# Recurrent mixers, cross-attention and top-4 mixture of experts over 256 tokens

A Trainium2 kernel in raw Bass, and a series of changes to it. Each change is traced through the code, then its result is given.

The kernel runs a whole model block on one NeuronCore, with a separate program for each engine and hand-counted semaphores between them. Its last part routes 256 tokens to 4 of 32 experts and loops over `total` expert steps, a trip count that SP, ACT, DVE and PE each load from `steps_i`. In a step DVE builds selection matrices, PE gathers 64 token slots into `PS[7]`, runs the gate and up matmuls into `PS[4]` and `PS[5]`, transposes the activation and runs the down matmuls into `PS[6]`. ACT copies `PS[6]` to `y_e`, and four scatter matmuls add it into `PS[0]` to `PS[3]`, which already hold the gated expert biases. After the loop DVE adds those four banks to `X`.

## The inputs

The reference program's inputs, by name, type and shape:

~~~text
x: float32 [1, 256, 1024]
mem: float32 [1, 256, 1024]
norm_mix_g: float32 [1, 1024]
w_in: float32 [1, 1024, 2816]
conv_w: float32 [1, 4, 512]
conv_b: float32 [1, 512]
lru_wx: float32 [1, 8, 64, 64]
lru_bx: float32 [1, 512]
lru_wa: float32 [1, 8, 64, 64]
lru_ba: float32 [1, 512]
lru_lambda: float32 [1, 512]
rwkv_mu: float32 [1, 1792]
rwkv_w0: float32 [1, 512]
rwkv_w_up: float32 [1, 64, 512]
rwkv_a0: float32 [1, 512]
rwkv_a_up: float32 [1, 64, 512]
rwkv_g_up: float32 [1, 128, 512]
rwkv_k_k: float32 [1, 512]
rwkv_k_a: float32 [1, 512]
rwkv_r_k: float32 [1, 8, 64]
rwkv_lnx_g: float32 [1, 512]
rwkv_lnx_b: float32 [1, 512]
w_out: float32 [1, 1024, 1024]
norm_xa_g: float32 [1, 1024]
norm_mem_g: float32 [1, 1024]
xa_wq: float32 [1, 1024, 1024]
xa_wk: float32 [1, 1024, 1024]
xa_wv: float32 [1, 1024, 1024]
xa_wo: float32 [1, 1024, 1024]
norm_ffn_g: float32 [1, 1024]
w_router: float32 [1, 1024, 32]
b_router: float32 [1, 32]
w_gu: float32 [1, 32, 1024, 2048]
b_gu: float32 [1, 32, 2048]
w_dn: float32 [1, 32, 1024, 1024]
b_dn: float32 [1, 32, 1024]
final_norm_g: float32 [1024]
~~~

## The kernel

This version passes the check below. Parts that the changes do not touch are left out, as marked.

~~~python
from contextlib import ExitStack
import numpy as np
import concourse.bass as bass
from concourse import mybir
ALU = mybir.AluOpType
ACT = mybir.ActivationFunctionType
F32 = mybir.dt.float32
I32 = mybir.dt.int32
AX_X = mybir.AxisListType.X
P = 128
T, D = 256, 1024
TT = T // P
KT = D // P
LRU_W = RW = 512
CT = RW // P
IN_W = 2816
HEAD = 64
NH = RW // HEAD
CH = 64
NCH = T // CH
XH, XD = 4, 256
NE = 32
SLOTS = 64
ROUNDS = T // SLOTS
EPS, GN_EPS = 1e-6, 64e-5
ROOT_D, ROOT_HEAD = float(np.sqrt(D)), float(np.sqrt(HEAD))
DECAY = float(np.exp(-0.5))
LIMIT, ALPHA = 7.0, 1.702
UNIT = 1024
PARAM_ROWS = [("norm_mix_g", KT), ("norm_mem_g", KT), ("norm_xa_g", KT), ("norm_ffn_g", KT),
# ... lines 31 to 33 left out
COL, NPAR = {}, 0
# ... lines 35 to 37 left out
SHARED = {}
# ... lines 39 to 62 left out
def build(nc, a, out):
    with ExitStack() as ctx:
        def sb(name, shape, dt=F32):
            return ctx.enter_context(nc.sbuf_tensor(name, shape, dt))
        sems = {}
        def S(name):
            name = SHARED.get(name, (name, 0))[0]
            if name not in sems:
                sems[name] = ctx.enter_context(nc.semaphore(name))
            return sems[name]
        def at(name, n):
            return S(name), SHARED[name][1] + n if name in SHARED else n
        A = sb("A", [P, 24576])
        B = sb("B", [P, 8192])
        X = sb("X", [P, TT, D])
        HT = sb("HT", [P, KT, T])
        MT = sb("MT", [P, KT, T])
        VX = sb("VX", [P, 2048])
        YT = sb("YT", [P, KT, T])
        R = sb("R", [P, 2, UNIT])
# ... lines 83 to 90 left out
        M = sb("M", [P, 2560])
# ... lines 92 to 114 left out
        PS = [ctx.enter_context(nc.psum_tensor(f"PS{i}", [P, 512], F32)) for i in range(8)]
        def U(i, n=1):
            return A[:, i * UNIT:(i + n) * UNIT]
        def chan(ap):
            return ap.rearrange("p (c t) -> p c t", c=CT)
        def heads(ap):
            return ap.rearrange("p (j h k) -> p j h k", j=2, h=NH)
        def col(name, c=0):
            return par[:, COL[name] + c:COL[name] + c + 1]
# ... lines 124 to 127 left out
        WB = B[:, :].rearrange("p (c n) -> p c n", c=KT)
        WV = {"xl": (w_in_q[0], 0), "gl": (w_in_q[1], 512), "r": (w_in_q[2], 1024),
# ... lines 130 to 133 left out
        V = VX[:, :].rearrange("p (m d) -> p m d", m=2)
# ... lines 135 to 140 left out
        AR = U(3, 2).rearrange("p (w c t) -> p w c t", w=2, c=CT)
# ... lines 142 to 150 left out
        G = heads(R[:, 1, :])
# ... lines 152 to 154 left out
        XW, XU = heads(U(7)), heads(U(2))
        DI = U(9)[:, 0:512].rearrange("p (n c k) -> p n c k", n=2, c=CT)
        Mt = U(9)[:, 512:1024].rearrange("p (n c k) -> p n c k", n=2, c=CT)
        NS = U(0)[:, 0:768].rearrange("p (n c k) -> p n c k", n=3, c=CT)
        Q = U(1).rearrange("p (n c k) -> p n c k", n=NCH, c=CT)
# ... lines 160 to 167 left out
        def prob(u):
            return A_prob[:, u, :]
        def prob_t(h):
            return A_probt[:, h % 2]
# ... lines 172 to 180 left out
        self_ = yt_f[:, 256:384].rearrange("p (i s) -> p i s", i=TT)
        sel_t = yt_f[:, 512:768].rearrange("p (i t) -> p i t", i=TT)
        xg = yt_f[:, 1024:1536].rearrange("p (c s) -> p c s", c=KT)
        act_t = yt_f[:, 1536:2048].rearrange("p (f m) -> p f m", f=4)
        vx_f = VX[:, :]
        m_g, m_s, m_u, m_a = (vx_f[:, i * 512:(i + 1) * 512] for i in range(4))
        y_e = R[:, 0, 0:512]
        fin = R[:, :, :]
        dram = {k: (v[0] if k not in ("x", "mem", "final_norm_g") else v) for k, v in a.items()}
# ... lines 190 to 192 left out
        def _(sp):
            sp.dma_start(X[:], dram["x"][0].rearrange("(i p) d -> p i d", p=P)).then_inc(S("ld_x"), 16)
            def load_in(name):
                w, at = WV[name]
                n = w.shape[2]
                sp.dma_start(w, krows(dram["w_in"][:, at:at + n])).then_inc(S("ld_" + name), 16)
# ... lines 199 to 212 left out
            def load_gu(e, q):
                src = dram["w_gu"][e, q * 256:(q + 1) * 256, :].rearrange("(c p) n -> p c n", p=P)
                dst = A[:, q * 4096:(q + 1) * 4096].rearrange("p (c n) -> p c n", c=2)
                sp.dma_start(dst, src).then_inc(S(f"ld_gu{q}"), 16)
            def load_dn(e, q):
                src = dram["w_dn"][e, q * 512:(q + 1) * 512, :].rearrange("(c p) n -> p c n", p=P)
                dst = A[:, (4 + q) * 4096:(5 + q) * 4096].rearrange("p (c n) -> p c n", c=4)
                sp.dma_start(dst, src).then_inc(S(f"ld_dn{q}"), 16)
# ... lines 221 to 232 left out
            def load_expert(e, i):
                sp.wait_ge(*at("used_b", i))
                sp.dma_start(bgu, dram["b_gu"][bass.ds(e, 1), :].rearrange("p (w g n) -> p w g n", w=2, g=2)).then_inc(S("ld_bgu"), 16)
                for q in range(4):
                    sp.wait_ge(*at(f"used_gu{q}", i))
                    load_gu(e, q)
                for q in range(2):
                    sp.wait_ge(*at(f"used_dn{q}", i))
                    load_dn(e, q)
            with sp.Fori(1, NE) as i:
                load_expert(i, i)
            sp.wait_ge(*at("steps", 1))
            total = sp.value_load(steps_i[0:1, 0:1], min_val=NE, max_val=NE * ROUNDS)
            with sp.If(total > NE):
                with sp.Fori(NE, total) as i:
                    load_expert(i % NE, i)
            sp.wait_ge(*at("y_out", TT))
# ... lines 250 to 252 left out
        def _(pool):
            pg = nc.gpsimd
            n = [0]
            def c(ins):
                n[0] += 1
                ins.then_inc(S("consts"), 1)
                pool.wait_ge(*at("consts", n[0]))
            c(pg.memset(neg_half[:], -0.5))
            c(pg.memset(ident[:], 0.0))
            c(pg.affine_select(out=ident[:], in_=ident[:], compare_op=ALU.not_equal, fill=1.0, base=0,
                               pattern=[[-1, P]], channel_multiplier=1))
            pool.sem_inc(S("ident"), 1)
            for w in (wx_bd, wa_bd):
                pg.memset(w, 0.0).then_inc(S("bd_zero"), 1)
# ... lines 267 to 306 left out
            c(pg.iota(slot_no[:], pattern=[[0, 2], [1, SLOTS]], base=0, channel_multiplier=0,
                      allow_small_or_imprecise_dtypes=True))
            pool.sem_inc(S("consts_all"), 1)
            def inv_root(dst, ss, shift, name, half):
                c(pg.tensor_scalar(dst, ss, shift, None, ALU.add))
                pg.tensor_tensor(dst, dst, half, ALU.pow).then_inc(S(name), 1)
# ... lines 313 to 323 left out
        def _(act):
            ac = nc.scalar
            made = {}
            def done(ins, name):
                sem = S(name)
                made[sem.name] = made.get(sem.name, 0) + 1
                ins.then_inc(sem, 1)
                act.wait_ge(sem, made[sem.name])
# ... lines 332 to 373 left out
            def shift_a(name, dst, mu0):
                n = 2 if name == "lora" else CT
                for c in range(n):
                    act.wait_ge(*at("u_" + name, c + 1))
                    b = PS[4 + c]
                    done(ac.activation(dst[:, c, :], b[:, 0:T], ACT.Identity, scale=omu[:, mu0 + c:mu0 + c + 1]),
                         "sa_" + name)
# ... lines 381 to 420 left out
            def k_copy(lo, hi):
                for c in range(lo, hi):
                    act.wait_ge(*at("pe_k", c + 1))
                    done(ac.copy(HT[:, c, :], PS[6 + c % 2][:, 0:T]), "K")
            def v_copy(lo, hi):
                for q in range(lo, hi):
                    act.wait_ge(*at("pe_v", q + 1))
                    done(ac.copy(V[:, q // 2, (q % 2) * 512:(q % 2) * 512 + 512], PS[6 + q % 2][:, :]), "V")
# ... lines 429 to 434 left out
            def out_of(name, banks, dst, made_name):
                act.wait_ge(*at(name, 1))
                for j in range(2):
                    done(ac.copy(dst[:, j], PS[banks + j][:, :].rearrange("p (h k) -> p h k", h=NH)), made_name)
# ... lines 439 to 442 left out
            out_of("N8_ps", 2, N8, "N8")
            v_copy(2, 4)
            out_of("E_ps", 0, E, "E")
            out_of("YW_ps", 4, Y1[0], "Y1")
            out_of("E2t_ps", 4, E2t, "E2t")
            act.wait_ge(*at("Yuv_ps", 1))
            for j in range(2):
                for np_ in range(2):
                    s = slice(64 * np_, 64 * np_ + 64)
                    done(ac.copy(Yuv[s, j ^ np_], PS[2 + j][s, :].rearrange("p (h k) -> p h k", h=NH)), "Yuv")
            for n in (1, 2):
                act.wait_ge(*at("S_ps", n))
                done(ac.copy(St[64:128, n - 1], PS[1][64:128, 0:256].rearrange("p (c k) -> p c k", c=CT)), "St_a")
            act.wait_ge(*at("yT_ps", 2))
            done(ac.copy(YT[:, 6:8, :], PS[1][:, :].rearrange("p (c t) -> p c t", c=2)), "yT_a")
            def square(name, r):
                for i in range(TT):
                    act.wait_ge(*at(name, i * 2 + 2))
                    done(ac.activation(YT[:, 4 * i:4 * i + 4, :], X[:, i, :].rearrange("p (c t) -> p c t", c=4),
                                       ACT.Square, accum_out=st[:, 4 + 4 * r + i:5 + 4 * r + i]), f"ss_x{r}")
            act.wait_ge(*at("pe_wout", 4))
            square("x1", 1)
            def turned(ps_name, gain, made_name):
                act.wait_ge(*at(ps_name, 4))
                for c in (4, 5, 6, 7):
                    done(ac.activation(MT[:, c, :], PS[c // 2][:, (c % 2) * 256:(c % 2) * 256 + 256], ACT.Identity,
                                       scale=col(gain, c)), made_name)
            turned("t_x1", "norm_xa_g", "x1T_a")
            for c in range(1, KT, 2):
                act.wait_ge(*at("pe_q", c + 1))
                done(ac.activation(YT[:, c, :], PS[4 + c % 4][:, 0:T], ACT.Identity, scale=float(XD) ** -0.5), "q_a")
            for u in range(2 * XH):
                act.wait_ge(*at("nmax", u + 1))
                done(ac.activation(prob(u), PS[u % 4][:, 0:T], ACT.Exp, bias=ast[:, 1, u:u + 1],
                                   accum_out=ast[:, 2, u:u + 1]), "expd")
            for u in range(XH):
                act.wait_ge(*at("pT_ps", u + 1))
                done(ac.copy(prob_t(u)[:, 1], PS[4 + 2 * (u % 2) + 1][:, 0:T]), "pT_a")
            for u in range(XH):
                act.wait_ge(*at("o_ps", 2 * u + 2))
                done(ac.copy(YT[:, 2 * u + 1, :], PS[2 * (u % 2) + 1][:, 0:T]), "oT_a")
            act.wait_ge(*at("pe_wo", 4))
            square("x2", 2)
            turned("t_x2", "norm_ffn_g", "x2T_a")
            for i in range(TT):
                act.wait_ge(*at("nl", i + 1))
                done(ac.activation(rt[:, 1, i, :], rt[:, 0, i, :], ACT.Exp, bias=top[:, i, 7:8]), "r_exp")
            act.wait_ge(*at("steps", 1))
            total = act.value_load(steps_i[0:1, 0:1], min_val=NE, max_val=NE * ROUNDS)
            with act.Fori(0, total) as i:
                act.wait_ge(*at("gate_in", i + 1))
                ac.activation(m_s, m_g, ACT.Sigmoid, scale=ALPHA).then_inc(S("gate_sig"), 1)
                act.wait_ge(*at("used_dn1", i + 1))
                act.wait_ge(*at("scattered", i))
                ac.copy(y_e, PS[6][:, :]).then_inc(S("y_sb"), 1)
            for i in range(TT):
                act.wait_ge(*at("x3", 2 * i + 2))
                done(ac.activation(yt_f[:, 0:1024], X[:, i, :], ACT.Square, accum_out=st[:, 16 + i:17 + i]), "ss_x3")
        @block.vector
        def _(dve):
            v = nc.vector
            made = {}
            def done(ins, name="dve_step"):
                sem = S(name)
                made[sem.name] = made.get(sem.name, 0) + 1
                ins.then_inc(sem, 1)
                dve.wait_ge(sem, made[sem.name])
            done(v.memset(VX[:], 0.0), "xl_pads")
            dve.wait_ge(*at("rs_x", 1))
            for i in range(TT):
                done(v.tensor_scalar(xn[:, i, :], X[:, i, :],
                                     st[:, 2 + i:3 + i], ROOT_D, ALU.mult, ALU.mult), "xn")
            dve.wait_ge(*at("par_ps", 1))
            done(v.tensor_copy(par[:, 0:NPAR], PS[7][:, 0:NPAR]), "par")
            done(v.tensor_scalar(omu[:], par[:, COL["rwkv_mu"]:COL["rwkv_mu"] + 14], -1.0, 1.0, ALU.mult, ALU.add), "omu")
            lm = par[:, COL["lru_lambda"]:COL["lru_lambda"] + CT]
            done(v.tensor_scalar(lam[:, 4, :], lm, -1.0, None, ALU.mult))
            done(v.tensor_tensor(lam[:, 0, :], lam[:, 4, :], lm, ALU.max), "lam_abs")
            dve.wait_ge(*at("lam_e", 1))
            done(v.tensor_scalar(lam[:, 2, :], lam[:, 1, :], 1.0, None, ALU.add), "lam_w")
            done(v.tensor_scalar(lam[:, 5, :], lam[:, 2, :], -1.0, None, ALU.add))
            dve.wait_ge(*at("rs_mem", 1))
            for i in range(TT):
                done(v.tensor_scalar(mem[:, i, :], mem[:, i, :], st[:, 6 + i:7 + i], ROOT_D, ALU.mult, ALU.mult), "memn")
            dve.wait_ge(*at("t_x", 2))
            for c in range(4):
                done(v.tensor_scalar(HT[:, c, :], PS[c // 2][:, (c % 2) * 256:(c % 2) * 256 + 256],
                                     col("norm_mix_g", c), None, ALU.mult), "hT_v")
            dve.wait_ge(*at("t_mem", 2))
            for c in range(4):
                done(v.tensor_scalar(MT[:, c, :], PS[c // 2][:, (c % 2) * 256:(c % 2) * 256 + 256],
                                     col("norm_mem_g", c), None, ALU.mult), "mT_v")
            dve.wait_ge(*at("lam_ln", 1))
            done(v.tensor_scalar(lam[:, 0, :], lam[:, 5, :], 0.0, None, ALU.is_equal))
            done(v.tensor_tensor(lam[:, 5, :], lam[:, 5, :], lam[:, 0, :], ALU.add))
            done(v.reciprocal(lam[:, 5, :], lam[:, 5, :]))
            done(v.tensor_tensor(lam[:, 3, :], lam[:, 3, :], lam[:, 5, :], ALU.mult))
            done(v.tensor_tensor(lam[:, 3, :], lam[:, 3, :], lam[:, 0, :], ALU.add))
            done(v.tensor_tensor(lam[:, 3, :], lam[:, 3, :], lam[:, 1, :], ALU.mult))
            done(v.scalar_tensor_tensor(out=lam[:, 3, :], in0=lam[:, 4, :], scalar=0.0, in1=lam[:, 3, :],
                                        op0=ALU.max, op1=ALU.add))
            done(v.tensor_scalar(lam[:, 6, :], lam[:, 3, :], 8.0, None, ALU.mult), "lam_rate")
            done(v.tensor_scalar(lam[:, 7, :], lam[:, 3, :], -8.0, None, ALU.mult), "lam_rate")
# ... lines 546 to 554 left out
            def shift_v(name, dst, mu0):
                n = 2 if name == "lora" else CT
                for c in range(n):
                    dve.wait_ge(*at("sa_" + name, c + 1))
                    done(v.scalar_tensor_tensor(out=dst[:, c, 1:T], in0=PS[4 + c][:, 0:T - 1],
                                                scalar=col("rwkv_mu", mu0 + c), in1=dst[:, c, 1:T],
                                                op0=ALU.mult, op1=ALU.add), "sv_" + name)
# ... lines 562 to 632 left out
            def out_of(name, banks, dst, made_name, add=None):
                dve.wait_ge(*at(name, 1))
                for j in range(2):
                    src = PS[banks + j][:, :].rearrange("p (h k) -> p h k", h=NH)
                    if add is None:
                        done(v.tensor_copy(dst[:, j], src), made_name)
                    else:
                        done(v.tensor_tensor(dst[:, j], src, add[:, j], ALU.add), made_name)
# ... lines 641 to 698 left out
            def add_to_x(ps_name, made_name):
                for u in range(4):
                    dve.wait_ge(*at(ps_name, u + 1))
                    i, h = u // 2, u % 2
                    xs = X[:, i, h * 512:(h + 1) * 512]
                    done(v.tensor_tensor(xs, PS[4 + u][:, :], xs, ALU.add), made_name)
            def norm_rows(r, made_name, dst):
                for i in range(TT):
                    dve.wait_ge(S(f"rs_x{r}"), i + 1)
                    at_ = 6 + 4 * r + i
                    done(v.tensor_scalar(dst[:, i, :], X[:, i, :], st[:, at_:at_ + 1], ROOT_D, ALU.mult, ALU.mult), made_name)
            def turned(ps_name, gain, made_name):
                dve.wait_ge(*at(ps_name, 2))
                for c in range(4):
                    done(v.tensor_scalar(MT[:, c, :], PS[c // 2][:, (c % 2) * 256:(c % 2) * 256 + 256],
                                         col(gain, c), None, ALU.mult), made_name)
            add_to_x("pe_wout", "x1")
            norm_rows(1, "x1n", xm)
            turned("t_x1", "norm_xa_g", "x1T_v")
            for c in range(0, KT, 2):
                dve.wait_ge(*at("pe_q", c + 1))
                done(v.tensor_scalar(YT[:, c, :], PS[4 + c % 4][:, 0:T], float(XD) ** -0.5, None, ALU.mult), "q_v")
            def row_max(u):
                dve.wait_ge(*at("sc_ps", u + 1))
                done(v.tensor_reduce(ast[:, 0, u:u + 1], PS[u % 4][:, 0:T], AX_X, ALU.max))
                done(v.tensor_scalar(ast[:, 1, u:u + 1], ast[:, 0, u:u + 1], -1.0, None, ALU.mult), "nmax")
            def normed(u):
                dve.wait_ge(*at("expd", u + 1))
                done(v.reciprocal(ast[:, 3, u:u + 1], ast[:, 2, u:u + 1]))
                done(v.tensor_scalar(prob(u), prob(u), ast[:, 3, u:u + 1], None, ALU.mult), "prob")
            for u in range(2 * XH + 1):
                if u < 2 * XH:
                    row_max(u)
                if u >= 1:
                    normed(u - 1)
            for u in range(XH):
                dve.wait_ge(*at("pT_ps", u + 1))
                done(v.tensor_copy(prob_t(u)[:, 0], PS[4 + 2 * (u % 2)][:, 0:T]), "pT_v")
            for u in range(XH):
                dve.wait_ge(*at("o_ps", 2 * u + 1))
                done(v.tensor_copy(YT[:, 2 * u, :], PS[2 * (u % 2)][:, 0:T]), "oT_v")
            add_to_x("pe_wo", "x2")
            norm_rows(2, "x2n", x3n)
            turned("t_x2", "norm_ffn_g", "x2T_v")
            for i in range(TT):
                dve.wait_ge(*at("rl_ps", i + 1))
                done(v.tensor_tensor(rt[:, 0, i, :], PS[4 + i][:, 0:NE], b_rt[:], ALU.add))
                done(v.max(top[:, i, :], rt[:, 0, i, :]))
                thr = top[:, i, 3:4]
                done(v.tensor_scalar(rt[:, 2, i, :], rt[:, 0, i, :], thr, None, ALU.is_gt))
                done(v.tensor_scalar(rt[:, 3, i, :], rt[:, 0, i, :], thr, None, ALU.is_equal))
                done(v.tensor_reduce(cnt[:, i:i + 1], rt[:, 2, i, :], AX_X, ALU.add))
                done(v.tensor_scalar(cnt[:, i:i + 1], cnt[:, i:i + 1], -1.0, 4.0, ALU.mult, ALU.add))
                done(v.tensor_tensor_scan(rt[:, 4, i, :], ones[:, 0:NE], rt[:, 3, i, :], 0.0, ALU.mult, ALU.add))
                done(v.tensor_scalar(rt[:, 4, i, :], rt[:, 4, i, :], cnt[:, i:i + 1], None, ALU.is_le))
                done(v.tensor_tensor(rt[:, 3, i, :], rt[:, 3, i, :], rt[:, 4, i, :], ALU.mult))
                done(v.tensor_tensor(rt[:, 5, i, :], rt[:, 2, i, :], rt[:, 3, i, :], ALU.add), "picked")
                done(v.tensor_scalar(top[:, i, 7:8], top[:, i, 0:1], -1.0, None, ALU.mult), "nl")
            for i in range(TT):
                dve.wait_ge(*at("r_exp", i + 1))
                done(v.tensor_tensor(rt[:, 1, i, :], rt[:, 1, i, :], rt[:, 5, i, :], ALU.mult))
                done(v.tensor_reduce(cnt[:, 2 + i:3 + i], rt[:, 1, i, :], AX_X, ALU.add))
                done(v.reciprocal(cnt[:, 2 + i:3 + i], cnt[:, 2 + i:3 + i]))
                done(v.tensor_scalar(gate[:, i, :], rt[:, 1, i, :], cnt[:, 2 + i:3 + i], None, ALU.mult), "gate")
            dve.wait_ge(*at("rank_ps", 3))
            for i in range(TT):
                done(v.scalar_tensor_tensor(out=key[:, i, :], in0=PS[6][:, i * NE:(i + 1) * NE], scalar=1.0,
                                            in1=rt[:, 5, i, :], op0=ALU.add, op1=ALU.mult))
            done(v.tensor_scalar(key[:], key[:], -1.0, None, ALU.add), "key")
            done(v.tensor_reduce(cnt[:, 4:5], PS[6][:, 2 * NE:3 * NE], AX_X, ALU.max))
            done(v.tensor_scalar(cnt[:, 5:6], cnt[:, 4:5], float(SLOTS), None, ALU.is_gt))
            for r in range(2, ROUNDS):
                done(v.scalar_tensor_tensor(out=cnt[:, 5:6], in0=cnt[:, 4:5], scalar=float(r * SLOTS),
                                            in1=cnt[:, 5:6], op0=ALU.is_gt, op1=ALU.add))
            done(v.tensor_scalar(cnt[:, 5:6], cnt[:, 5:6], float(NE), float(NE), ALU.mult, ALU.add))
            done(v.tensor_copy(steps_i[:], cnt[:, 5:6]), "steps_v")
            dve.wait_ge(*at("gt_ps", 2))
            done(v.tensor_copy(gate_t[:], PS[7][0:NE, 0:T]), "gate_t")
            dve.sem_inc(S("steps"), 1)
            total = dve.value_load(steps_i[0:1, 0:1], min_val=NE, max_val=NE * ROUNDS)
            gcol = par[:, COL["norm_ffn_g"]:COL["norm_ffn_g"] + KT].unsqueeze(2).broadcast_to([P, KT, SLOTS])
            with dve.Fori(0, total) as i:
                e = i % NE
                dve.wait_ge(*at("turned", i))
                for t in range(TT):
                    k_e = key[:, t, bass.ds(e, 1)]
                    v.tensor_scalar(self_[:, t, :], slot_no[:, 0, :], k_e, None, ALU.is_equal).then_inc(S("selected"), 1)
                    v.tensor_scalar(sel[:, t], slot_no[:], k_e, gate[:, t, bass.ds(e, 1)], ALU.is_equal,
                                    ALU.mult).then_inc(S("selected"), 1)
                dve.wait_ge(*at("selected", 4 * i + 4))
                for t in range(TT):
                    k_e = key[:, t, bass.ds(e, 1)]
                    v.tensor_scalar(k_e, k_e, float(SLOTS), None, ALU.subtract).then_inc(S("key_moved"), 1)
                dve.wait_ge(*at("gathered", i + 1))
                v.tensor_tensor(xg, PS[7][:, :].rearrange("p (c s) -> p c s", c=KT), gcol, ALU.mult).then_inc(S("xg"), 1)
                dve.wait_ge(*at("turned", i + 1))
                v.tensor_copy(sel_t, PS[7][:, 0:256].rearrange("p (i t) -> p i t", i=TT)).then_inc(S("sel_t"), 1)
                dve.wait_ge(*at("used_gu3", i + 1))
                v.tensor_scalar(m_g, PS[4][:, :], LIMIT, None, ALU.min).then_inc(S("gate_in"), 1)
                v.tensor_scalar(m_u, PS[5][:, :], LIMIT, -LIMIT, ALU.min, ALU.max).then_inc(S("up_in"), 1)
                dve.wait_ge(*at("up_in", i + 1))
                v.scalar_tensor_tensor(out=m_a, in0=m_u, scalar=1.0, in1=m_g, op0=ALU.add, op1=ALU.mult).then_inc(S("up_gate"), 1)
                dve.wait_ge(*at("up_gate", i + 1))
                dve.wait_ge(*at("gate_sig", i + 1))
                v.tensor_tensor(m_a, m_a, m_s, ALU.mult).then_inc(S("act_sb"), 1)
                dve.wait_ge(*at("act_ps", i + 1))
                v.tensor_copy(act_t, PS[6][:, :].rearrange("p (f m) -> p f m", f=4)).then_inc(S("act_t"), 1)
                dve.wait_ge(*at("key_moved", 2 * i + 2))
            dve.wait_ge(*at("scattered", total))
            for u in range(4):
                i, h = u // 2, u % 2
                xs = X[:, i, h * 512:(h + 1) * 512]
                done(v.tensor_tensor(xs, PS[u][:, :], xs, ALU.add), "x3")
            dve.wait_ge(*at("ld_fing", 16))
            for i in range(TT):
                dve.wait_ge(S("rs_x3"), i + 1)
                done(v.tensor_scalar(X[:, i, :], X[:, i, :], st[:, 18 + i:19 + i], ROOT_D, ALU.mult, ALU.mult))
                done(v.tensor_tensor(fin[:, i, :], X[:, i, :], fin_g, ALU.mult), "y_out")
        @block.tensor
        def _(pe):
            mm, tr = nc.tensor.matmul, nc.tensor.transpose
            def turn(src, name, banks=0):
                for q in range(4):
                    for c in (2 * q, 2 * q + 1):
                        for i in range(TT):
                            x = tr(PS[q][:, (c % 2) * 256 + i * P:(c % 2) * 256 + i * P + P],
                                   src[:, i, c * P:(c + 1) * P], ident[:])
                    x.then_inc(S(name), 1)
            pe.wait_ge(*at("ident", 1))
            pe.wait_ge(*at("ld_par", 16 * len(PARAM_ROWS)))
            tr(PS[7][:, 0:NPAR], par_rows[0:NPAR, :], ident[0:NPAR, 0:NPAR]).then_inc(S("par_ps"), 1)
            pe.wait_ge(*at("xn", 2))
            turn(xn, "t_x")
            pe.wait_ge(*at("memn", 2))
            pe.wait_ge(*at("hT_v", 4))
            pe.wait_ge(*at("hT_a", 4))
            turn(mem, "t_mem")
            def u_tiles(name, lo, hi, free):
                w, _ = WV[name]
                pe.wait_ge(*at("ld_" + name, 16))
                for c in range(lo, hi):
                    if free:
                        pe.wait_ge(*at(free, c + 1))
                    for k in range(KT):
                        x = mm(PS[4 + c][:, 0:T], w[:, k, c * P:(c + 1) * P], HT[:, k, :], start=(k == 0), stop=(k == KT - 1))
                    x.then_inc(S("u_" + name), 1)
            pe.wait_ge(*at("par", 1))
            u_tiles("xl", 0, CT, None)
            u_tiles("gl", 0, CT, "xl")
            u_tiles("r", 0, CT, "gelu")
            u_tiles("k", 0, CT, "sv_r")
            pe.wait_ge(*at("ld_lruw", 64))
            pe.wait_ge(*at("mT_a", 4))
            pe.wait_ge(*at("mT_v", 4))
            for c in range(CT):
                pe.wait_ge(*at("conv", 4 * c + 4))
                mm(PS[c][:, 0:T], wx_bd[:, c, :], xc[:, c, :], start=True, stop=True)
                mm(PS[c][:, T:2 * T], wa_bd[:, c, :], xc[:, c, :], start=True, stop=True).then_inc(S("lru_gates"), 1)
            u_tiles("lora", 0, 2, "sv_k")
            pe.wait_ge(*at("sv_k", 4))
# ... lines 859 to 863 left out
            for c in range(CT):
                for h in range(2):
                    x = mm(PS[2 * h + c // 2][:, (c % 2) * T:(c % 2) * T + T], wa_up[64 * h:64 * h + 64, c * P:(c + 1) * P],
                           lora[64 * h:64 * h + 64, 0, :], start=True, stop=True)
            x.then_inc(S("z_a"), 1)
            pe.wait_ge(*at("sv_v", CT))
            for i in range(TT):
                mm(PS[4 + i][:, :], lora[:, 1, i * P:(i + 1) * P], g_up[:], start=True, stop=True).then_inc(S("g_ps"), 1)
            def k_tile(c):
                if c == 0:
                    pe.wait_ge(*at("ld_wk", 16))
                    pe.wait_ge(*at("sv_v", CT))
                if c >= 2:
                    pe.wait_ge(*at("K", c - 1))
                for k in range(KT):
                    x = mm(PS[6 + c % 2][:, 0:T], WB[:, k, c * P:(c + 1) * P], MT[:, k, :], start=(k == 0), stop=(k == KT - 1))
                x.then_inc(S("pe_k"), 1)
            def v_part(q):
                m, h = q // 2, q % 2
                if q == 0:
                    pe.wait_ge(*at("ld_wv", 16))
                    pe.wait_ge(*at("K", KT))
                if q >= 2:
                    pe.wait_ge(*at("V", q - 1))
                for k in range(KT):
                    x = mm(PS[6 + q % 2][:, :], MT[:, k, m * P:(m + 1) * P], WB[:, k, h * 512:(h + 1) * 512],
                           start=(k == 0), stop=(k == KT - 1))
                x.then_inc(S("pe_v"), 1)
# ... lines 892 to 894 left out
            for c in range(2):
                mm(PS[c][:, :], head_ones[:], U(1)[:, c * 512:(c + 1) * 512], start=True, stop=True).then_inc(S("kk_ss"), 1)
            for c in range(KT):
                k_tile(c)
            def to_tokens(src, banks):
                for i in range(TT):
                    for c in range(CT):
                        x = tr(PS[banks + i][:, c * P:(c + 1) * P], src[:, c, i * P:(i + 1) * P], ident[:])
                    x.then_inc(S("tok_ps"), 1)
# ... lines 904 to 917 left out
            for i in range(TT):
                for c in range(CT):
                    x = mm(PS[2][:, i * NH + 2 * c:i * NH + 2 * c + 2], rkk[:, c, i * P:(i + 1) * P],
                           head_ones[:, 0:P:64], start=True, stop=True)
            x.then_inc(S("bonus_ps"), 1)
            for q in range(4):
# ... lines 924 to 932 left out
                for np_ in range(2):
                    t0 = (2 * i + np_) * CH
                    for c in range(CT):
                        for hp in range(2):
                            h = slice(64 * hp, 64 * hp + 64)
                            x = mm(PS[2 + 2 * (q % 2) + hp][64 * np_:64 * np_ + 64, c * 128:(c + 1) * 128].rearrange("p (w k) -> p w k", w=2),
                                   src[h, c, t0:t0 + CH], AR[h, :, c, t0:t0 + CH], start=True, stop=True)
                            if np_ == 1 and c == CT - 1:
                                x.then_inc(S("st_ps"), 1)
            pe.wait_ge(*at("tok_v", 4))
            for i in range(TT):
                if i == 1:
                    pe.wait_ge(*at("st", 6))
                for np_ in range(2):
                    t0 = (2 * i + np_) * CH
                    for c in range(CT):
                        for hp in range(2):
                            h = slice(64 * hp, 64 * hp + 64)
                            x = mm(PS[2 * i + hp][64 * np_:64 * np_ + 64, c * 64:(c + 1) * 64],
                                   AR[h, 0, c, t0:t0 + CH], bt_c[h, c, t0:t0 + CH], start=True, stop=True)
                            if np_ == 1 and c == CT - 1:
                                x.then_inc(S("n_ps"), 1)
            def product(bank, name, *terms):
                for flip in range(2):
                    for h in range(NH):
                        for np_ in range(2):
                            j = np_ ^ flip
                            rows = slice(64 * np_, 64 * np_ + 64)
                            for n, (l, r) in enumerate(terms):
                                x = mm(PS[bank + j][rows, h * 64:(h + 1) * 64], l(rows, np_, j)[:, h], r(rows, np_, j)[:, h],
                                       start=(n == 0), stop=(n == len(terms) - 1))
                x.then_inc(S(name), 1)
# ... lines 965 to 1032 left out
            for n in (1, 2):
# ... lines 1034 to 1037 left out
                for c in range(CT):
                    for hp in range(2):
                        h = slice(64 * hp, 64 * hp + 64)
                        o = PS[hp][h, c * 64:(c + 1) * 64]
                        mm(o, ident[h, h], NS[h, n, c, :], start=True, stop=False)
                        x = mm(o, Mt[h, n - 1, c, :], prev[h, c, :], start=False, stop=True)
                x.then_inc(S("S_ps"), 1)
            pe.wait_ge(*at("Q", 3))
            pe.wait_ge(*at("St_a", 2))
            pe.wait_ge(*at("St_v", 2))
            for i in range(TT):
                if i == 1:
                    pe.wait_ge(*at("Yuv", 4))
                for c in range(CT):
                    for np_ in range(2):
# ... lines 1053 to 1056 left out
                        for hp in range(2):
                            h = slice(64 * hp, 64 * hp + 64)
                            x = mm(PS[4 - 2 * i + hp][64 * np_:64 * np_ + 64, c * 64:(c + 1) * 64],
                                   Q[h, n, c, :], state[h, c, :], start=True, stop=True)
                x.then_inc(S("Ys_ps"), 1)
            pe.wait_ge(*at("y_rwkv", 1))
# ... lines 1063 to 1068 left out
            def project(src, w, name):
                for u in range(4):
                    i, h = u // 2, u % 2
                    for k in range(KT):
                        x = mm(PS[4 + u][:, :], src[:, k, i * P:(i + 1) * P], w[:, k, h * 512:(h + 1) * 512],
                               start=(k == 0), stop=(k == KT - 1))
                    x.then_inc(S(name), 1)
# ... lines 1076 to 1101 left out
            def turn_prob(h):
                pe.wait_ge(*at("prob", 2 * h + 2))
                if h >= 2:
                    pe.wait_ge(*at("pT_a", h - 1))
                    pe.wait_ge(*at("pT_v", h - 1))
                for m in range(2):
                    for i in range(TT):
                        x = tr(PS[4 + 2 * (h % 2) + m][:, i * P:(i + 1) * P], prob(2 * h + i)[:, m * P:(m + 1) * P], ident[:])
                x.then_inc(S("pT_ps"), 1)
            def head_out(h):
                pe.wait_ge(*at("pT_a", h + 1))
                pe.wait_ge(*at("pT_v", h + 1))
                if h == 0:
                    pe.wait_ge(*at("expd", 2 * XH))
                if h >= 2:
                    pe.wait_ge(*at("oT_a", h - 1))
                    pe.wait_ge(*at("oT_v", h - 1))
                for d in range(2):
                    for m in range(2):
                        x = mm(PS[2 * (h % 2) + d][:, 0:T], V[:, m, (2 * h + d) * P:(2 * h + d + 1) * P], prob_t(h)[:, m],
                               start=(m == 0), stop=(m == 1))
                    x.then_inc(S("o_ps"), 1)
            turn_prob(0)
            turn_prob(1)
            head_out(0)
            head_out(1)
            turn_prob(2)
            turn_prob(3)
            head_out(2)
            head_out(3)
            pe.wait_ge(*at("oT_a", 4))
            pe.wait_ge(*at("oT_v", 4))
            pe.wait_ge(*at("ld_wo2", 16))
            project(YT, WB, "pe_wo")
            pe.wait_ge(*at("x2n", 2))
            turn(x3n, "t_x2")
            pe.wait_ge(*at("x2T_a", 4))
            pe.wait_ge(*at("x2T_v", 4))
            pe.wait_ge(*at("ld_late", 64))
            for i in range(TT):
                for k in range(KT):
                    x = mm(PS[4 + i][:, 0:NE], MT[:, k, i * P:(i + 1) * P], w_rt[:, k, :], start=(k == 0), stop=(k == KT - 1))
                x.then_inc(S("rl_ps"), 1)
            pe.wait_ge(*at("picked", 2))
            m0, m1 = rt[:, 5, 0, :], rt[:, 5, 1, :]
            mm(PS[6][:, 0:NE], before[:], m0, start=True, stop=True).then_inc(S("rank_ps"), 1)
            mm(PS[6][:, NE:2 * NE], ones[:], m0, start=True, stop=False)
            mm(PS[6][:, NE:2 * NE], before[:], m1, start=False, stop=True).then_inc(S("rank_ps"), 1)
            mm(PS[6][:, 2 * NE:3 * NE], ones[:], m0, start=True, stop=False)
            mm(PS[6][:, 2 * NE:3 * NE], ones[:], m1, start=False, stop=True).then_inc(S("rank_ps"), 1)
            pe.wait_ge(*at("gate", 2))
            for i in range(TT):
                tr(PS[7][0:NE, i * P:(i + 1) * P], gate[:, i, :], ident[:]).then_inc(S("gt_ps"), 1)
            pe.wait_ge(*at("gate_t", 1))
            pe.wait_ge(*at("ld_bdn", 16))
            for u in range(4):
                mm(PS[u][:, :], gate_t[:, (u // 2) * P:(u // 2) * P + P], bdn[:, (u % 2) * 512:(u % 2) * 512 + 512],
                   start=True, stop=True)
            pe.wait_ge(*at("steps", 1))
            total = pe.value_load(steps_i[0:1, 0:1], min_val=NE, max_val=NE * ROUNDS)
            with pe.Fori(0, total) as i:
                pe.wait_ge(*at("selected", 4 * i + 4))
                pe.wait_ge(*at("sel_t", i))
                for c in range(KT):
                    for t in range(TT):
                        x = mm(PS[7][:, c * SLOTS:(c + 1) * SLOTS], x3n[:, t, c * P:(c + 1) * P], self_[:, t, :],
                               start=(t == 0), stop=(t == TT - 1))
                x.then_inc(S("gathered"), 1)
                pe.wait_ge(*at("ld_bgu", 16 * (i + 1)))
                pe.wait_ge(*at("act_sb", i))
                for w in range(2):
                    for g in range(2):
                        x = mm(PS[4 + w][64 * g:64 * g + 64, :], ones[0:1, 0:SLOTS], bgu[:, w, g, :], start=True, stop=False)
                x.then_inc(S("used_b"), 1)
                pe.wait_ge(*at("xg", i + 1))
                for q in range(4):
                    pe.wait_ge(*at(f"ld_gu{q}", 16 * (i + 1)))
                    for c in range(2):
                        for w in range(2):
                            for g in range(2):
                                x = mm(PS[4 + w][64 * g:64 * g + 64, :], xg[:, 2 * q + c, :], gu[q][:, c, w, g, :],
                                       start=False, stop=(q == 3 and c == 1))
                    x.then_inc(S(f"used_gu{q}"), 1)
                for t in range(TT):
                    x = tr(PS[7][:, t * P:(t + 1) * P], sel[:, t].rearrange("p w s -> p (w s)"), ident[:])
                x.then_inc(S("turned"), 1)
                pe.wait_ge(*at("act_sb", i + 1))
                pe.wait_ge(*at("y_sb", i))
                for f in range(4):
                    x = tr(PS[6][:, f * P:(f + 1) * P], m_a[:, f * P:(f + 1) * P], ident[:])
                x.then_inc(S("act_ps"), 1)
                pe.wait_ge(*at("act_t", i + 1))
                for q in range(2):
                    pe.wait_ge(*at(f"ld_dn{q}", 16 * (i + 1)))
                    for c in range(4):
                        for g in range(2):
                            x = mm(PS[6][64 * g:64 * g + 64, :], act_t[:, c, 64 * q:64 * q + 64], dn[q][:, c, g, :],
                                   start=(q == 0 and c == 0), stop=(q == 1 and c == 3))
                    x.then_inc(S(f"used_dn{q}"), 1)
                pe.wait_ge(*at("y_sb", i + 1))
                pe.wait_ge(*at("sel_t", i + 1))
                for t in range(TT):
                    for g in range(2):
                        h = slice(64 * g, 64 * g + 64)
                        x = mm(PS[2 * t + g][:, :], sel_t[h, t, :], y_e[h, :], start=False, stop=True,
                               skip_group_check=True)
                x.then_inc(S("scattered"), 1)
_NAMES = ['x', 'mem', 'norm_mix_g', 'w_in', 'conv_w', 'conv_b', 'lru_wx', 'lru_bx', 'lru_wa', 'lru_ba',
          'lru_lambda', 'rwkv_mu', 'rwkv_w0', 'rwkv_w_up', 'rwkv_a0', 'rwkv_a_up', 'rwkv_g_up', 'rwkv_k_k',
          'rwkv_k_a', 'rwkv_r_k', 'rwkv_lnx_g', 'rwkv_lnx_b', 'w_out', 'norm_xa_g', 'norm_mem_g', 'xa_wq',
          'xa_wk', 'xa_wv', 'xa_wo', 'norm_ffn_g', 'w_router', 'b_router', 'w_gu', 'b_gu', 'w_dn', 'b_dn',
          'final_norm_g']
def kernel(**inputs):
    import numpy as _np
    import concourse.bacc as _bacc
    from concourse import mybir as _mybir
    from concourse.bass_utils import run_bass_kernel_spmd as _run
    nc = _bacc.Bacc("TRN2", target_bir_lowering=False, num_devices=1)
    arrays, aps = {}, {}
    for name in _NAMES:
        arr = _np.ascontiguousarray(inputs[name])
        arrays[f"in_{name}"] = arr
        aps[name] = nc.dram_tensor(f"in_{name}", arr.shape, _mybir.dt.from_np(arr.dtype), kind="ExternalInput").ap()
    out = nc.dram_tensor("out", (1, T, D), _mybir.dt.float32, kind="ExternalOutput").ap()
    build(nc, aps, out)
    r = _run(nc, [arrays], core_ids=[0])
    return r.results[0]["out"]
~~~

## The check

Each version is built for the chip and then run in the instruction-level simulator with its race detector on. The run must end, and the outputs must be finite and agree with the reference within bounds. A version can fail by a data race (a PSUM bank conflict among them), a semaphore race, a deadlock, NaN or inf, wrong values, a read of memory that it has not written, or a refusal by the build. The simulator fills memory that was never written with NaN and refuses most reads of bytes that still belong to an earlier tile.

## Change 1, to the kernel above

~~~diff
--- before.py
+++ after.py
@@ -489,6 +489,7 @@
                 done(ac.activation(rt[:, 1, i, :], rt[:, 0, i, :], ACT.Exp, bias=top[:, i, 7:8]), "r_exp")
             act.wait_ge(*at("steps", 1))
             total = act.value_load(steps_i[0:1, 0:1], min_val=NE, max_val=NE * ROUNDS)
+            act.sem_inc(S("y_sb"), 1)
             with act.Fori(0, total) as i:
                 act.wait_ge(*at("gate_in", i + 1))
                 ac.activation(m_s, m_g, ACT.Sigmoid, scale=ALPHA).then_inc(S("gate_sig"), 1)
@@ -776,10 +777,12 @@
             done(v.tensor_copy(gate_t[:], PS[7][0:NE, 0:T]), "gate_t")
             dve.sem_inc(S("steps"), 1)
             total = dve.value_load(steps_i[0:1, 0:1], min_val=NE, max_val=NE * ROUNDS)
+            dve.sem_inc(S("sel_t"), 1)
+            dve.sem_inc(S("act_sb"), 1)
             gcol = par[:, COL["norm_ffn_g"]:COL["norm_ffn_g"] + KT].unsqueeze(2).broadcast_to([P, KT, SLOTS])
             with dve.Fori(0, total) as i:
                 e = i % NE
-                dve.wait_ge(*at("turned", i))
+                dve.wait_ge(*at("turned", i + 1))
                 for t in range(TT):
                     k_e = key[:, t, bass.ds(e, 1)]
                     v.tensor_scalar(self_[:, t, :], slot_no[:, 0, :], k_e, None, ALU.is_equal).then_inc(S("selected"), 1)
@@ -791,7 +794,7 @@
                     v.tensor_scalar(k_e, k_e, float(SLOTS), None, ALU.subtract).then_inc(S("key_moved"), 1)
                 dve.wait_ge(*at("gathered", i + 1))
                 v.tensor_tensor(xg, PS[7][:, :].rearrange("p (c s) -> p c s", c=KT), gcol, ALU.mult).then_inc(S("xg"), 1)
-                dve.wait_ge(*at("turned", i + 1))
+                dve.wait_ge(*at("turned", i + 2))
                 v.tensor_copy(sel_t, PS[7][:, 0:256].rearrange("p (i t) -> p i t", i=TT)).then_inc(S("sel_t"), 1)
                 dve.wait_ge(*at("used_gu3", i + 1))
                 v.tensor_scalar(m_g, PS[4][:, :], LIMIT, None, ALU.min).then_inc(S("gate_in"), 1)
@@ -804,7 +807,7 @@
                 dve.wait_ge(*at("act_ps", i + 1))
                 v.tensor_copy(act_t, PS[6][:, :].rearrange("p (f m) -> p f m", f=4)).then_inc(S("act_t"), 1)
                 dve.wait_ge(*at("key_moved", 2 * i + 2))
-            dve.wait_ge(*at("scattered", total))
+            dve.wait_ge(*at("scattered", total + 1))
             for u in range(4):
                 i, h = u // 2, u % 2
                 xs = X[:, i, h * 512:(h + 1) * 512]
@@ -1159,16 +1162,18 @@
                    start=True, stop=True)
             pe.wait_ge(*at("steps", 1))
             total = pe.value_load(steps_i[0:1, 0:1], min_val=NE, max_val=NE * ROUNDS)
+            pe.sem_inc(S("scattered"), 1)
+            pe.sem_inc(S("turned"), 1)
             with pe.Fori(0, total) as i:
                 pe.wait_ge(*at("selected", 4 * i + 4))
-                pe.wait_ge(*at("sel_t", i))
+                pe.wait_ge(*at("sel_t", i + 1))
                 for c in range(KT):
                     for t in range(TT):
                         x = mm(PS[7][:, c * SLOTS:(c + 1) * SLOTS], x3n[:, t, c * P:(c + 1) * P], self_[:, t, :],
                                start=(t == 0), stop=(t == TT - 1))
                 x.then_inc(S("gathered"), 1)
                 pe.wait_ge(*at("ld_bgu", 16 * (i + 1)))
-                pe.wait_ge(*at("act_sb", i))
+                pe.wait_ge(*at("act_sb", i + 1))
                 for w in range(2):
                     for g in range(2):
                         x = mm(PS[4 + w][64 * g:64 * g + 64, :], ones[0:1, 0:SLOTS], bgu[:, w, g, :], start=True, stop=False)
@@ -1185,8 +1190,8 @@
                 for t in range(TT):
                     x = tr(PS[7][:, t * P:(t + 1) * P], sel[:, t].rearrange("p w s -> p (w s)"), ident[:])
                 x.then_inc(S("turned"), 1)
-                pe.wait_ge(*at("act_sb", i + 1))
-                pe.wait_ge(*at("y_sb", i))
+                pe.wait_ge(*at("act_sb", i + 2))
+                pe.wait_ge(*at("y_sb", i + 1))
                 for f in range(4):
                     x = tr(PS[6][:, f * P:(f + 1) * P], m_a[:, f * P:(f + 1) * P], ident[:])
                 x.then_inc(S("act_ps"), 1)
@@ -1198,8 +1203,8 @@
                             x = mm(PS[6][64 * g:64 * g + 64, :], act_t[:, c, 64 * q:64 * q + 64], dn[q][:, c, g, :],
                                    start=(q == 0 and c == 0), stop=(q == 1 and c == 3))
                     x.then_inc(S(f"used_dn{q}"), 1)
-                pe.wait_ge(*at("y_sb", i + 1))
-                pe.wait_ge(*at("sel_t", i + 1))
+                pe.wait_ge(*at("y_sb", i + 2))
+                pe.wait_ge(*at("sel_t", i + 2))
                 for t in range(TT):
                     for g in range(2):
                         h = slice(64 * g, 64 * g + 64)
~~~

The change gives `y_sb`, `sel_t`, `act_sb`, `scattered` and `turned` one extra increment before the expert loop and raises most waits on them by one, leaving ACT's `scattered` wait at `i`. Two things are to be checked: whether ACT's copy into `y_e` still follows the previous step's scatter matmuls that read it, and whether every raised wait, up to `scattered` at `total + 1`, is reached exactly when its data is ready.

ACT passes `act.wait_ge(*at("used_dn1", i + 1))` before `ac.copy(y_e, PS[6][:, :])`. `used_dn1` gets one increment per step, from the last down matmul, and in PE's program that matmul of step `i` stands behind the four scatter matmuls of step `i - 1`. The Trainium skill's TensorE page states that matmuls complete in program order, so this count means those four have finished with `y_e`. From step 1 on, `scattered` at `i` vouches only for scatters through step `i - 2`, but the copy does not rest on it.

Each of the five semaphores gets one early increment and one per step, so n events stand as n + 1. PE's waits on `sel_t`, `act_sb` and `y_sb` at `i + 1` and `i + 2`, and DVE's on `turned`, therefore name the same events as `i` and `i + 1` did. `total + 1` on `scattered` needs all `total` scatters.

In step 0 the smallest raised waits ask for 1. ACT, DVE and PE each issue their early increments before their own loop, so no circle can form.

Verdict: it passes the check.

Result: the version passed the check.

## Change 2, on top of change 1

~~~diff
--- before.py
+++ after.py
@@ -494,7 +494,7 @@
                 act.wait_ge(*at("gate_in", i + 1))
                 ac.activation(m_s, m_g, ACT.Sigmoid, scale=ALPHA).then_inc(S("gate_sig"), 1)
                 act.wait_ge(*at("used_dn1", i + 1))
-                act.wait_ge(*at("scattered", i))
+                act.wait_ge(*at("scattered", i + 1))
                 ac.copy(y_e, PS[6][:, :]).then_inc(S("y_sb"), 1)
             for i in range(TT):
                 act.wait_ge(*at("x3", 2 * i + 2))
~~~

The change raises ACT's wait on `scattered` before the copy into `y_e` from `i` to `i + 1`. Two things are to be checked: whether PE's early increment and its scatters bring `scattered` to `i + 1` without themselves needing the `y_sb` increment of that same copy, and whether that count means that the previous step's scatter matmuls have finished reading `y_e`.

PE runs `pe.sem_inc(S("scattered"), 1)` before its loop, then adds one per step on the last scatter matmul. When ACT stands before copy `i`, the value `i + 1` needs the early increment and the scatters of steps 0 to `i - 1`. The scatter of step `i - 1` waits for `y_sb` at `(i - 1) + 2 = i + 1`, which is ACT's early increment plus copies 0 to `i - 1`. Copy `i` itself would bring `y_sb` to `i + 2`, which step `i`'s scatter is the first to ask for. In step 0 ACT needs 1, and PE has supplied that before entering its loop. No wait leads back to the copy it guards.

The early increment stands for no matmul, so the other `i` increments are exactly the scatters of steps 0 to `i - 1`. Each is attached to the matmul into `PS[3]`, the last of the four. The TensorE page of the Trainium skill has matmuls completing in program order, so the other three reads of `y_e[h, :]` are over too. The copy overwrites `y_e` only after every earlier scatter has read it.

Verdict: it passes the check.

Result: the version passed the check.

## Change 3, on top of change 2

~~~diff
--- before.py
+++ after.py
@@ -782,7 +782,7 @@
             gcol = par[:, COL["norm_ffn_g"]:COL["norm_ffn_g"] + KT].unsqueeze(2).broadcast_to([P, KT, SLOTS])
             with dve.Fori(0, total) as i:
                 e = i % NE
-                dve.wait_ge(*at("turned", i + 1))
+                dve.wait_ge(*at("turned", i))
                 for t in range(TT):
                     k_e = key[:, t, bass.ds(e, 1)]
                     v.tensor_scalar(self_[:, t, :], slot_no[:, 0, :], k_e, None, ALU.is_equal).then_inc(S("selected"), 1)
~~~

The change lowers DVE's wait on `turned` at the top of the expert loop from `i + 1` to `i`, while the early increment of `turned` stays. Two things are to be checked: whether the previous step's transposes have finished reading `sel` before DVE rewrites it, and whether the previous step's gather matmuls have finished reading `self_` before DVE rewrites it.

`turned` holds PE's early increment plus one per step from the last transpose of `sel`. At the top of step `i` the value `i` vouches only for transposes through step `i - 2`. But DVE has already passed `dve.wait_ge(*at("turned", i + 2))` in step `i - 1`, before copying `sel_t`. There the number is `(i - 1) + 2 = i + 1`: the early increment and the transposes of steps 0 to `i - 1`. DVE's queue is strict FIFO, so its writes of `sel` in step `i` come after that wait. In step 0 no transpose of `sel` precedes the write.

`self_` is read by the gather matmuls, whose last one increments `gathered` once per step, with no early increment. In step `i - 1` DVE passed `dve.wait_ge(*at("gathered", i + 1))` before writing `xg`, which there asks for `i`, the gathers of steps 0 to `i - 1`. Matmuls complete in program order, so all 16 gather matmuls of that step had read `self_`. Both rewrites stay ordered by waits that DVE met one step earlier.

Verdict: it passes the check.

Result: the version passed the check.

## Change 4, on top of change 2

~~~diff
--- before.py
+++ after.py
@@ -1173,7 +1173,7 @@
                                start=(t == 0), stop=(t == TT - 1))
                 x.then_inc(S("gathered"), 1)
                 pe.wait_ge(*at("ld_bgu", 16 * (i + 1)))
-                pe.wait_ge(*at("act_sb", i + 1))
+                pe.wait_ge(*at("act_sb", i))
                 for w in range(2):
                     for g in range(2):
                         x = mm(PS[4 + w][64 * g:64 * g + 64, :], ones[0:1, 0:SLOTS], bgu[:, w, g, :], start=True, stop=False)
~~~

The change lowers PE's wait on `act_sb` before the bias matmuls from `i + 1` to `i`, while the early increment of `act_sb` stays. Two things are to be checked: whether DVE's previous-step reads of `PS[4]` and `PS[5]` into `m_g` and `m_u` are complete before the `start=True` matmuls overwrite those banks, and whether the transposes into `PS[6]` still follow the current step's final write of `m_a`.

`act_sb` holds DVE's early increment plus one per `v.tensor_tensor(m_a, m_a, m_s, ALU.mult)`. At the bias matmuls of step `i` the value `i` vouches only for products through step `i - 2`. PE, however, passed `pe.wait_ge(*at("act_sb", i + 2))` in step `i - 1`, where it asked for `i + 1`: the early increment and the products of steps 0 to `i - 1`. Before that last product DVE had waited for `up_gate`, whose instruction had waited for `up_in`, the read of `PS[5]`. It had also waited for `gate_sig`, and ACT's sigmoid had waited for `gate_in`, the read of `PS[4]`. Both reads were complete. For step 0 the last earlier readers of these banks are the router adds, and PE waited for `picked` at 2 after them.

The wait before the transposes of `m_a` still asks for `i + 2`. That is the early increment and `i + 1` products, so step `i`'s product, the final write of `m_a`, is complete when PE reads it into `PS[6]`.

Verdict: it passes the check.

Result: the version passed the check.
